# A change to a kernel

A Trainium2 kernel in raw Bass. Each change is traced through the code before it is run; then its result is given, and at the end why.

## The inputs

From the reference program:

~~~python
D_MODEL = 1024
BATCH = 1
SEQ = 256
DEPTH = 1
DEC_BATCH = 8
DEC_SEQ = 1
PAST_LEN = 2048
PAGE_SIZE = 128
N_META = 16
H_A = 4
DK_A = 128
DV_A = 128
D_A_K = H_A * DK_A
D_A_V = H_A * DV_A
H_B = 4
DK_B = 128
DV_B = 128
D_B_K = H_B * DK_B
D_B_V = H_B * DV_B
CONV_W = 4
D_CONV = 2 * D_B_K + D_B_V
CHUNK = 64
D_IN = 2 * D_A_K + 2 * D_A_V + D_CONV + 2 * H_B + D_B_V + 2 * D_MODEL
N_EXPERTS = 32
TOP_K = 4
D_FF = D_MODEL
SWIGLU_LIMIT = 7.0
SWIGLU_ALPHA = 1.702
MOE_BLOCK = 128
RMS_EPS = 1e-6
L2_EPS = 1e-6
kernel_name = "hgrn2_gdn_parallel_moe_step"
~~~

The reference program's inputs, by name, type and shape:

~~~text
x_prompt: float32 [1, 256, 1024]
x_sample: float32 [8, 1, 1024]
state_hgrn: float32 [1, 8, 4, 128, 128]
state_gdn: float32 [1, 8, 4, 128, 128]
state_conv: float32 [1, 8, 3, 1536]
meta_tokens: float32 [16, 1024]
lb_param: float32 [2, 512]
norm_mix: float32 [1, 1024]
w_in: float32 [1, 1024, 6152]
conv_w: float32 [1, 4, 1536]
a_log: float32 [1, 4]
dt_bias: float32 [1, 4]
hgrn_norm_w: float32 [1, 128]
gdn_norm_w: float32 [1, 128]
w_oa: float32 [1, 512, 1024]
w_ob: float32 [1, 512, 1024]
w_out: float32 [1, 1024, 1024]
norm_ffn: float32 [1, 1024]
w_router: float32 [1, 1024, 32]
b_router: float32 [1, 32]
w_gu: float32 [1, 32, 1024, 2048]
b_gu: float32 [1, 32, 2048]
w_down: float32 [1, 32, 1024, 1024]
b_down: float32 [1, 32, 1024]
norm_final: float32 [1024]
~~~

## The kernel

This version passes the check below. Parts that the changes do not touch are left out, as marked.

~~~python
import concourse.bass as bass
from concourse import mybir
from contextlib import ExitStack
F32 = mybir.dt.float32
BF16 = mybir.dt.bfloat16
I32 = mybir.dt.int32
U32 = mybir.dt.uint32
ALU = mybir.AluOpType
ACT = mybir.ActivationFunctionType
AX = mybir.AxisListType
RMS_EPS = 1e-6
L2_EPS = 1e-6
# ... lines 13 to 15 left out
def hybrid_decoder_step(nc, x_prompt, x_sample, state_hgrn, state_gdn, state_conv, meta_tokens, lb_param,
                        norm_mix, w_in, conv_w, a_log, dt_bias, hgrn_norm_w, gdn_norm_w, w_oa, w_ob, w_out,
                        norm_ffn, w_router, b_router, w_gu, b_gu, w_down, b_down, norm_final,
                        y_prompt, y_sample, hgrn_prompt, gdn_prompt, conv_prompt,
                        hgrn_sample, gdn_sample, conv_sample):
    _, SEQ, D = x_prompt.shape
    NS = x_sample.shape[0]
    NM = meta_tokens.shape[0]
    _, _, H, DK, DV = state_hgrn.shape
    CW = conv_w.shape[1]
    DC = state_conv.shape[3]
    NE = w_gu.shape[1]
    KT = D // 128
    FC = DC // 128
    LEAD = 16
    T = LEAD + NM + SEQ
    TP = 96
    NI = T // TP
    C = 32
    NCC = TP // C
    NCH = T // C
    TURN = [1, 2, 3, 4, 0, 5, 6, 7, 8]
    TURN_B = [1, 2, 3, 4, 5, 6, 7, 0, 8]
    HT = H * T
    CAP = 64
    NBX = NE + (T * TOP_K) // CAP
# ... lines 42 to 45 left out
    HF = D // 2
    AB0 = 4 * H * DK + DC
    WCH = 512
    NCHUNK = (w_in.shape[2] - 2 * H) // WCH
    NRING = 3
    Q_, F_, I_, G_, QB_, KB_, VB_, Z_, GA_, GB_ = 0, 4, 8, 12, 16, 20, 24, 28, 32, 40
    NFT = 48
    ORDER = [4, 5, 6, 0, 1, 2, 3, 7, 8, 9, 10, 11]
# ... lines 54 to 59 stand in the diff
    AHEAD = 4
    GU0 = 16
    ctx = ExitStack()
    with ctx:
        def sb(name, shape, dt=F32):
            return ctx.enter_context(nc.sbuf_tensor(name, shape, dt))
# ... lines 66 to 69 left out
        ring = sb("ring", [128, 12, 2048])
        proj = sb("proj", [128, NFT, T])
        states = sb("states", [128, NS * H, DV])
        x_tok = sb("x_tok", [TP, NI, D])
        feat = sb("feat", [128, KT, T])
        wide = sb("wide", [128, 3, HT])
        ident = sb("ident", [128, 128])
        ones = sb("ones", [128, 128])
        tri = sb("tri", [TP, NCC, C])
        causal = sb("causal", [128, C])
        strict = sb("strict", [128, C])
# ... lines 81 to 87 stand in the diff
        ringf = ring[:].rearrange("p s n -> p (s n)")
        win_buf = [ringf[:, 4096 * j:4096 * (j + 1)].rearrange("p (k n) -> p k n", k=KT) for j in range(NRING)]
        woa_sb = ringf[:, 0:4096].rearrange("p (k n) -> p k n", k=H)
        wob_sb = ringf[:, 4096:8192].rearrange("p (k n) -> p k n", k=H)
        wout_lo = ringf[:, 8192:12288].rearrange("p (k n) -> p k n", k=H)
        statesf = states[:].rearrange("p s n -> p (s n)")
        wout_hi = statesf.rearrange("p (k n) -> p k n", k=H)
        work = ringf[:, 12288:24576]
        def wk(at, n, parts=128):
            return work[0:parts, at:at + n]
        def chunk_rows(at):
            return wk(at, NCH * 128).rearrange("p (n d) -> p n d", n=NCH)
        def chunk_blocks(at):
            return wk(at, NCH * C).rearrange("p (n t) -> p n t", n=NCH)
        kdA, vtA, kbe, kdB, vb = (chunk_rows(at) for at in (0, 1152, 3072, 4608, 7296))
        PT, AT, LT, MT, XT = (chunk_blocks(at) for at in (2304, 2592, 8448, 8736, 9024))
        v_new, v_new0 = wk(9312, 128), wk(9440, 128)
        o_sb, v0, sq_out = (wk(5760 + 128 * j, 128) for j in range(3))
        NP = NI * NCC * H
        pairM = wk(9600, C * C, NP).rearrange("p (s t) -> p s t", s=C)
# ... lines 108 to 113 stand in the diff
        featf = feat[:].rearrange("p k t -> p (k t)")
        conv_new = work[96:96 + NS + 3, 9600:9600 + DC]
        decB = wide[:, 2, 1024:1024 + H * NI * NCC].rearrange("p (h c) -> p h c", h=H)
        xnT = proj[:, GA_:GA_ + KT, :]
        projf = proj[:].rearrange("p f t -> p (f t)")
        b_f32 = projf[0:3 * NE, 0:3 * D]
# ... lines 120 to 123 left out
        share = projf[:, 12832:12832 + T]
# ... lines 125 to 131 left out
        nfin_b = projf[0:TP, 7744:7744 + D]
        nffn_b = projf[0:TP, 11520:11520 + D]
        x2h = projf[0:TP, 3072:3072 + NI * D].rearrange("p (i d) -> p i d", i=NI)
        spA, spB = (wide[:, 2, 512 * j:512 * j + 512].rearrange("p (h v) -> p h v", h=H) for j in range(2))
        cv = [wk(3072 + 1536 * g, HT) for g in range(3)]
# ... lines 137 to 139 left out
        v_diag_A, v_diag_B = projf[:, 12672:13696], wk(0, 1024)
        st4 = states[:].rearrange("p (b h) v -> p b h v", h=H)
# ... lines 142 to 148 left out
        prmT = small(74)
# ... lines 150 to 155 left out
        ab = small(24, parts=TP).rearrange("p (i h) -> p i h", i=NI)
        gt, bt, Gt, Gl = (small(12, parts=TP).rearrange("p (i h) -> p i h", i=NI) for _ in range(4))
        alb, dtb = small(H, parts=TP), small(H, parts=TP)
        ss, rstd = small(NI, parts=TP), small(NI, parts=TP)
        conv_pack = small(FC * (NS + 3)).rearrange("p (f c) -> p f c", f=FC)
        smx, smy = (small(FC * NS).rearrange("p (f b) -> p f b", f=FC) for _ in range(2))
# ... lines 162 to 194 left out
        b3 = rsmall(3 * D // 2, parts=3 * NE).bitcast(BF16)
# ... lines 196 to 198 left out
        bank = lambda j: ps[:, j, :]
        pair_dram = dram("pair_dram", [NP, C, C])
        inv_dram = dram("inv_dram", [NP, C, C])
        sg = {name: sem(name) for name in """
            x_in0 x_in1 x_in2 prm_in buf_in ab_in par_in
            win_in0 win_in1 win_in2
            consts lead_zero  pairX_one
            x_summed x_normed x_turned feat_ready
              ptile_done bank_free
# ... lines 208 to 215 left out
            stA_in stB_in stA_decayed stB_decayed stA_outer stA_added stB_outer stB_added stA_stored stB_stored
# ... lines 217 to 219 left out
            x2_summed x2_normed x2_turned xTa_ready xTb_ready lg_done sel_made route_in nffn_in bias_in nfin_in
            route_consts top_exp rank_done cnt_done
            hot_built rows_picked rows_taken hotg_built share_turned
            gu_used down_used wait_passed xg_turned xg_ready sel_gu_ready sel_dn_ready b3_ready b3_less
            gate_clipped up_clipped sig_ready gu_mult hid_ready hid_turned hidT_ready y_ready
            share_ready comb_done comb_taken f_summed f_ready out_stored
             act_step pool_step dve_step
# ... lines 227 to 235 stand in the diff
            shared = sem(owner)
            mark.update({name: (shared, n + 1) for n, name in enumerate(names.split())})
        w_arrived = [sem(f"w_arrived{j}") for j in range(12)]
        class Steps:
# ... lines 240 to 245 left out
            def tell(self, ins, name, n=1):
                own, count = mark[name] if name in mark else (sg[name], n)
                ins.then_inc(own, 1)
                self.eng.wait_ge(own, count)
# ... lines 250 to 269 stand in the diff
                if n >= NRING:
                    sp.wait_ge(sg["ptile_done"], 4 * (n - NRING + 1))
                sp.dma_start(win_buf[n % NRING], w_in[0, :, col:col + WCH].rearrange("(k p) n -> p k n", p=128)) \
# ... lines 273 to 278 stand in the diff
                    .then_inc(sg["pair_stored"], 16)
            sp.wait_ge(sg["pair_stored"], 16 * H)
            sp.dma_start(pairM, pair_dram).then_inc(sg["pair_in"], 16)
            sp.wait_ge(sg["oA_done"], 5)
            sp.dma_start(hgrn_sample[0].rearrange("b h k v -> k (b h) v"), states[:]).then_inc(sg["stA_stored"], 16)
            sp.wait_ge(sg["stA_stored"], 16)
            sp.dma_start(states[:], state_gdn[0].rearrange("b h k v -> k (b h) v")).then_inc(sg["stB_in"], 16)
            win_load(NCHUNK - 1)
            sp.wait_ge(*mark["inv_ready"])
# ... lines 288 to 292 left out
            for n, (w, src, name) in enumerate(((woa_sb, w_oa[0], "woa_in"), (wob_sb, w_ob[0], "wob_in"),
                                                (wout_lo, w_out[0, 0:512, :], "wout_in"))):
                sp.wait_ge(sg["ptile_done"], NFT - 8 + 4 * n)
                sp.dma_start(w, src.rearrange("(k p) n -> p k n", p=128)).then_inc(sg[name], 16)
# ... lines 297 to 304 left out
            def gu_load(e, k):
                src = w_gu[0, e, 128 * k:128 * k + 128, :] if isinstance(e, int) else \
                    w_gu[0][bass.ds(e, 1), 128 * k:128 * k + 128, :].rearrange("a p n -> (a p) n")
                sp.dma_start(ring[:, k, :], src).then_inc(w_arrived[k], 16)
            def down_load(e, k):
                src = w_down[0, e, 256 * k:256 * k + 256, :] if isinstance(e, int) else \
                    w_down[0][bass.ds(e, 1), 256 * k:256 * k + 256, :].rearrange("a p n -> (a p) n")
                sp.dma_start(ring[:, KT + k, :].rearrange("p (j n) -> p j n", j=2),
                             src.rearrange("(j p) n -> p j n", p=128)).then_inc(w_arrived[KT + k], 16)
# ... lines 314 to 321 left out
            for k in range(4):
                sp.sem_inc(w_arrived[KT + k], 16)
# ... lines 324 to 336 left out
            with sp.Fori(2, NE - 1) as b:
# ... lines 338 to 341 left out
            sp.wait_ge(*mark["nb_ready"])
            nb = sp.value_load(nbi[0:1, 0:1], min_val=NE, max_val=NBX)
            with sp.If(nb > NE):
                with sp.Fori(NE - 1, nb - 1) as b:
# ... lines 346 to 352 left out
        def _(pool):
            L = Steps(pool, "pool_step")
            gp = nc.gpsimd
            gp.memset(x_tok[0:32, 0, :], 0.0).then_inc(sg["lead_zero"], 1)
            def masked(out, pattern, base, mult, op=ALU.is_ge, fill=0.0):
                L(gp.affine_select(out=out, in_=out, compare_op=op, fill=fill, base=base, pattern=pattern,
# ... lines 359 to 365 stand in the diff
            masked(tri[:], [[-C, NCC], [0, C]], 0, 1)
            L(gp.memset(diag[:], 0.0))
            L(gp.memset(lead[:], 1.0))
            for m, base in ((causal, 0), (strict, -1)):
                L(gp.memset(m[:], 1.0))
                for h in range(H):
                    masked(m[C * h:C * h + C], [[1, C]], base, -1)
            for h in range(H):
                masked(diag[C * h:C * h + C], [[-1, C]], 0, 1, ALU.not_equal, 1.0)
                masked(lead[C * h:C * h + C], [[0, 1]], -LEAD, 1)
            L(gp.memset(keep[:], 1.0))
            L(gp.memset(keep[:].rearrange("p (c t) -> p c t", t=C)[:, :, 0:1], 0.0))
            gp.sem_inc(sg["consts"], 1)
            pool.wait_ge(sg["x_turned"], NI)
            L(gp.memset(pairX, 0.0))
            gp.affine_select(out=pairX, in_=pairX, compare_op=ALU.not_equal, fill=1.0, base=0,
                             pattern=[[1, C], [-1, C]], channel_multiplier=0).then_inc(sg["pairX_one"], 1)
            pool.wait_ge(sg["stA_in"], 16)
            pool.wait_ge(*mark["a_fg"])
            for b in range(NS):
                L(gp.tensor_tensor(st4[:, b], st4[:, b], smf[:, :, b:b + 1].to_broadcast([128, H, DV]), ALU.mult))
            gp.sem_inc(sg["stA_decayed"], 1)
            pool.wait_ge(sg["bank_free"], 4 + NEARLY + 4)
            pool.wait_ge(sg["n_sig"], 1)
            flat4 = lambda g: proj[:, g:g + H, :].rearrange("p h t -> p (h t)")
            gp.tensor_tensor(flat4(G_), flat4(G_), flat4(F_), ALU.mult).then_inc(sg["silu_done"], 1)
            pool.wait_ge(sg["n_sig"], 2)
            gp.tensor_tensor(flat4(Z_), flat4(Z_), W1, ALU.mult).then_inc(sg["silu_done"], 1)
            pool.wait_ge(sg["stB_in"], 16)
            pool.wait_ge(sg["G_exps"], 2)
            for b in range(NS):
                L(gp.tensor_tensor(st4[:, b], st4[:, b], sbeg[:, :, b:b + 1].to_broadcast([128, H, DV]), ALU.mult))
            gp.sem_inc(sg["stB_decayed"], 1)
# ... lines 399 to 401 left out
            iot = lambda out, pattern, base, mult: L(gp.iota(out, pattern=pattern, base=base, channel_multiplier=mult,
# ... lines 403 to 409 left out
            L(gp.memset(eh3, 0.0))
            for q in range(3):
                masked(eh3[:, 0:NE], [[-1, NE]], -NE * q, 1, ALU.not_equal, 1.0)
            L(gp.memset(rank, 0.0))
            L(gp.memset(gate, 0.0))
            L(gp.memset(triT, 1.0))
            masked(triT, [[1, TP]], -1, -1)
            L(gp.memset(hole, 1.0))
            masked(hole, [[0, 1]], -NS, 1)
            masked(hole, [[0, 1]], LEAD - 1, -1)
            L(gp.memset(lower, -1.0))
            for q in range(2):
                masked(lower[:, q:q + 1], [[0, 1]], -NE * (q + 1), 1)
            gp.sem_inc(sg["route_consts"], 1)
            def pick(out, b, name):
                gp.tensor_copy(out, eh3[:, bass.ds(b, 1)].to_broadcast([3 * NE, CAP])).then_inc(sg[name], 1)
            pick(sel_gu, 0, "sel_gu_ready")
            pick(sel_dn, 0, "sel_dn_ready")
            gp.sem_inc(sg["sel_dn_ready"], AHEAD)
            pool.wait_ge(*mark["nb_ready"])
            nb = pool.value_load(nbi[0:1, 0:1], min_val=NE, max_val=NBX)
            with pool.Fori(1, nb) as b:
                pool.wait_ge(sg["gate_clipped"], AHEAD + b)
                pool.sem_inc(sg["wait_passed"], 1)
                pick(sel_gu, b, "sel_gu_ready")
                pool.wait_ge(sg["down_used"], DOWN0 + 4 * b - 3)
                pool.sem_inc(sg["wait_passed"], 1)
                pick(sel_dn, b, "sel_dn_ready")
        @block.tensor
        def _(pe):
            mm = nc.tensor.matmul
# ... lines 441 to 474 stand in the diff
                if k0 == 0:
                    pe.wait_ge(sg["bank_free"], 4 + n - (n < ONE_BANK))
                for k in range(k0, k1):
                    last = mm(bank(7 if n >= ONE_BANK else 6 + n % 2)[:, 0:T],
                              win_buf[n // 4 % NRING][:, k, 128 * (n % 4):128 * (n % 4) + 128],
                              feat[:, k, :], start=k == 0, stop=k == KT - 1)
                if k1 == KT:
                    last.then_inc(sg["ptile_done"], 1)
            def project(n0, n1):
                for n in range(n0, n1):
                    project_part(n, 0, KT)
            def turn_tokens(b0, src):
                for n in range(NCH):
                    for h in range(H):
                        last = mm(psf[C * h:C * h + C, 512 * b0 + DV * n:512 * b0 + DV * n + DV],
# ... lines 490 to 496 stand in the diff
            for g in range(2):
                pe.wait_ge(sg["sq_ready"], g + 1)
                if g:
                    pe.wait_ge(sg["vA_taken"], 1)
                at0 = 512 * 3 * (1 - g)
                for n in range(0, HT, 512):
# ... lines 503 to 508 stand in the diff
            for h in range(H):
                for i in range(NI):
                    mm(bank(i)[:, TP * h:TP * h + TP], gt[:, i, h:h + 1].to_broadcast([TP, 128]), tri2, start=True, stop=True)
                mm(bank(0)[:, H * TP + NS * h:H * TP + NS * h + NS], gt[:, 0, h:h + 1].to_broadcast([TP, 128]),
                   ident[0:TP, 0:NS], start=True, stop=True)
            for i in range(NI):
                for h in range(H):
                    last = mm(bank(i)[C * h:C * h + C, 512 - TP:512], gt[:, i, h:h + 1].to_broadcast([TP, C]), tri2,
                              start=True, stop=True)
            last.then_inc(mark["bcast_done"][0], 1)
            pe.wait_ge(*mark["conv_packed"])
# ... lines 520 to 526 stand in the diff
                for h in range(H):
                    last = mm(bank(3)[C * h:C * h + C, C * n:C * n + C], proj[:, F_ + h, C * n:C * n + C],
                              wideh(0)[:, h, C * n:C * n + C], start=True, stop=True)
            last.then_inc(mark["scA_done"][0], 1)
            project(30, 31)
            pe.wait_ge(*mark["G_taken"])
# ... lines 533 to 535 left out
            for n in range(NCH):
                for h in range(H):
                    last = mm(psf[C * h:C * h + C, 2 * C * n:2 * C * n + 2 * C], proj[:, KB_ + h, C * n:C * n + C],
                              qk[:, h, :, C * n:C * n + C], start=True, stop=True)
            last.then_inc(mark["scB_done"][0], 1)
            for i in range(NI):
                for h in range(H):
                    last = mm(bank(2)[C * h:C * h + C, TP * i:TP * i + TP], bt[:, i, h:h + 1].to_broadcast([TP, C]),
                              ident[0:TP, 0:TP], start=True, stop=True)
            last.then_inc(mark["beta_done"][0], 1)
            project(31, 32)
            pe.wait_ge(*mark["kA_ready"])
            pe.wait_ge(*mark["PT_ready"])
            turn_tokens(3, Q_).then_inc(sg["kA_turned"], 1)
            project(32, 33)
            pe.wait_ge(*mark["stA_packed"])
# ... lines 552 to 556 left out
            def sample_outer(r, keys, v_diag):
                for h in range(H):
                    last = mm(bank(h), keys[rows[h], 0, :], v_diag[rows[h], 512 * r:512 * r + 512], start=True, stop=True)
# ... lines 560 to 581 left out
            def turnA(j):
# ... lines 583 to 585 left out
                tr(bank(5)[:, 0:128], o_sb, ident[:]).then_inc(sg["oA_turned"], 1)
            pe.wait_ge(sg["kB_taken"], 1)
            pe.wait_ge(sg["vB_taken"], 1)
            pe.wait_ge(*mark["stA_diag"])
            pe.wait_ge(*mark["stA_packed"])
# ... lines 591 to 619 left out
            last.then_inc(mark["wT_done"][0], 1)
# ... lines 621 to 628 left out
            def turnB(j):
# ... lines 630 to 632 left out
                if j == 2:
                    pe.wait_ge(*mark["stB_delta"])
                tr(bank(6)[:, 0:128], o_sb, ident[:]).then_inc(sg["oB_turned"], 1)
            def fill(n, second):
                if n < 4:
                    project_part(ONE_BANK + n, 4 * second, 4 * second + 4)
                elif n < 8:
                    m = 2 * (n - 4) + second
                    if m == 0:
                        pe.wait_ge(sg["bank_free"], 4 + NFT)
# ... lines 643 to 648 left out
            for n in range(NCH):
                j = TURN_B.index(n) if n else 0
                if n:
                    pe.wait_ge(sg["stateB_upd"], H * n)
                    if n == 1:
                        pe.wait_ge(sg["wT_taken"], 1)
                        pe.wait_ge(*mark["qdec_ready"])
# ... lines 656 to 678 left out
                if n == 3:
                    pe.wait_ge(sg["stB_decayed"], 1)
                    pe.wait_ge(*mark["stB_packed"])
                    pe.wait_ge(sg["gB_done"], 2)
                    sample_read(6, True).then_inc(mark["stB_kS"][0], 1)
                if n in (4, 5):
                    pe.wait_ge(sg["stateB_upd"], H * (n + 1))
                    pe.wait_ge(*mark["stB_diag"])
# ... lines 687 to 717 left out
            def logits(i):
                if i == 0:
                    pe.wait_ge(*mark["w_rt_ready"])
# ... lines 721 to 767 left out
            def turn_rows(b):
                pe.wait_ge(sg["rows_taken"], b + 1)
                pe.sem_inc(sg["wait_passed"], 1)
# ... lines 771 to 784 left out
            def turn_hid(b):
                pe.wait_ge(sg["hid_ready"], AHEAD + b + 1)
                pe.sem_inc(sg["wait_passed"], 1)
# ... lines 788 to 832 left out
            for name in ("share_turned", "hid_turned"):
                pe.sem_inc(sg[name], AHEAD)
            pe.sem_inc(sg["gu_used"], GU0)
            pe.sem_inc(sg["down_used"], DOWN0)
            pe.sem_inc(sg["comb_taken"], COMB0)
# ... lines 838 to 844 left out
            pe.wait_ge(*mark["nb_ready"])
            nb = pe.value_load(nbi[0:1, 0:1], min_val=NE, max_val=NBX)
            with pe.Fori(1, nb - 2) as b:
# ... lines 848 to 859 left out
            pe.wait_ge(sg["y_ready"], AHEAD + nb + 1)
            for i in range(NI):
                combine(6 * nb + COMB0 - 6, i)
        @block.scalar
# ... lines 864 to 879 stand in the diff
            L(f(lbt, lbt, ACT.Exp))
            L.tell(f(omlb, omlb, ACT.Exp), "lb_exp")
            act.wait_ge(*mark["g_pre"])
            L(f(Gl, Gl, ACT.Exp))
            L.tell(f(Gl, Gl, ACT.Ln, bias=1.0), "g_exp")
            L.tell(f(bt, ab[:, :, H:2 * H], ACT.Sigmoid), "beta_sig")
# ... lines 886 to 890 left out
            def inverse_root(out, src, done, n, scale=1.0):
                L(f(out, src, ACT.Ln, scale=scale, bias=epsb[:, 0:1]))
                L.tell(f(out, out, ACT.Exp, scale=-0.5), done, n)
            def tile_bank(n):
                return 4 + n % 4 if n < NEARLY else 6 + n % 2 if n < ONE_BANK else 7
            def take_tiles(n0, n1):
                for n in range(n0, n1):
                    act.wait_ge(sg["ptile_done"], n + 1)
                    f(proj[:, 4 * ORDER[n // 4] + n % 4, :], bank(tile_bank(n))[:, 0:T], ACT.Copy) \
                        .then_inc(sg["bank_free"], 1)
            with act.Fori(0, FC // 4) as it:
                for m in range(4):
                    act.wait_ge(sg["ptile_done"], 4 * it + m + 1)
                    f(proj[:, bass.ds(4 * it + (QB_ + m), 1), :], bank(4 + m)[:, 0:T].rearrange("p (a t) -> p a t", a=1),
                      ACT.Copy).then_inc(sg["bank_free"], 1)
            take_tiles(12, 16)
            conv_sigmoid(0)
            act.wait_ge(sg["bank_free"], 4 + 16)
# ... lines 909 to 911 left out
            act.wait_ge(sg["bank_free"], 4 + 20)
            L.tell(f(wideh(1), group(F_), ACT.Sigmoid), "a_sig", 2)
            L.tell(f(wideh(2), group(F_), ACT.Sigmoid, scale=-1.0), "a_sig", 3)
# ... lines 915 to 922 left out
            act.wait_ge(sg["x_turned"], NI)
            L.tell(f(vtA, by_chunk(psf[:, 0:NCH * DV]), ACT.Copy), "vA_taken", 1)
            act.wait_ge(*mark["a_fg"])
# ... lines 926 to 931 left out
            act.wait_ge(*mark["a_diff"])
# ... lines 933 to 935 left out
            act.wait_ge(*mark["bcast_done"])
# ... lines 937 to 940 left out
            act.wait_ge(*mark["conv_turned"])
# ... lines 942 to 945 left out
            act.wait_ge(*mark["lt_diff"])
# ... lines 947 to 949 left out
            act.wait_ge(*mark["a_kdiff"])
# ... lines 951 to 954 left out
            act.wait_ge(*mark["scA_done"])
            act.wait_ge(sg["bank_free"], 4 + NEARLY + 8)
# ... lines 957 to 970 left out
            act.wait_ge(*mark["wT_done"])
# ... lines 972 to 986 left out
            act.dma_start(gdn_sample[0].rearrange("b h k v -> k (b h) v"), states[:]).then_inc(sg["stB_stored"], 16)
            act.wait_ge(sg["bank_free"], 4 + NFT)
            L.tell(f(proj[:, GB_:NFT, :], proj[:, GB_:NFT, :], ACT.Sigmoid), "gates_sig", 2)
            act.wait_ge(sg["gB_done"], NCH)
            for p in range(3):
                act.dma_start(b_f32[NE * p:NE * p + NE, 0:2 * D], b_gu[0]).then_inc(sg["bias_in"], 16)
                act.dma_start(b_f32[NE * p:NE * p + NE, 2 * D:3 * D], b_down[0]).then_inc(sg["bias_in"], 16)
            act.dma_start(br_b, b_router.to_broadcast([TP, NE])).then_inc(sg["route_in"], 16)
            act.wait_ge(sg["merged_ready"], KT)
            act.dma_start(nffn_b, norm_ffn.to_broadcast([TP, D])).then_inc(sg["nffn_in"], 16)
            act.dma_start(nfin_b, norm_final.rearrange("(a d) -> a d", a=1).to_broadcast([TP, D])).then_inc(sg["nfin_in"], 16)
# ... lines 998 to 1017 left out
            act.wait_ge(*mark["top_diff"])
            L.tell(f(ge, ge, ACT.Exp), "top_exp")
            act.sem_inc(sg["y_ready"], AHEAD + 1)
            act.sem_inc(sg["hidT_ready"], AHEAD)
# ... lines 1022 to 1024 left out
            def sigmoid(b):
                act.wait_ge(sg["gate_clipped"], AHEAD + b + 1)
                f(hid_s, hid_g, ACT.Sigmoid, scale=SWIGLU_ALPHA).then_inc(sg["sig_ready"], 1)
# ... lines 1028 to 1038 left out
            act.wait_ge(*mark["nb_ready"])
            nb = act.value_load(nbi[0:1, 0:1], min_val=NE, max_val=NBX)
            with act.Fori(1, nb - 2) as b:
# ... lines 1042 to 1052 left out
            L(f(smx[:, 0, 0:1], epsb[:, 0:1], ACT.Sqrt))
            for i in range(NI):
                act.wait_ge(sg["comb_taken"], 6 * nb + COMB0 + 2 * i - 4)
                L(f(x2h[:, i, :], x_tok[:, i, :], ACT.Square, accum_out=ss[:, i:i + 1]))
                L.tell(f(rstd[:, i:i + 1], ss[:, i:i + 1], ACT.Sqrt, scale=1.0 / D, bias=epsb[0:TP, 0:1]), "f_summed", i + 1)
            for i in range(NI):
                act.wait_ge(sg["f_ready"], i + 1)
                if i == 0:
                    act.dma_start(y_sample[:, 0, :], x_tok[0:NS, 0, :]).then_inc(sg["out_stored"], 16)
                    act.dma_start(y_prompt[0, 0:TP - 32, :], x_tok[32:TP, 0, :]).then_inc(sg["out_stored"], 16)
                else:
                    act.dma_start(y_prompt[0, TP * i - 32:TP * i + 64, :], x_tok[:, i, :]).then_inc(sg["out_stored"], 16)
            act.wait_ge(sg["out_stored"], 16 * (NI + 1))
            act.wait_ge(sg["conv_stored"], 48)
        @block.vector
        def _(dve):
            L = Steps(dve, "dve_step")
            v = nc.vector
            tt, ts, stt = v.tensor_tensor, v.tensor_scalar, v.scalar_tensor_tensor
# ... lines 1072 to 1104 stand in the diff
            L(tt(Gt, ab[:, :, 0:H], dtb3, ALU.add))
            L(ts(gt, Gt, 0.0, None, ALU.max))
            L(ts(Gl, Gt, -1.0, None, ALU.mult))
            L.tell(tt(Gl, Gt, Gl, ALU.min), "g_pre")
            dve.wait_ge(sg["g_exp"], 1)
            L(tt(gt, gt, Gl, ALU.add))
            L(tt(gt, gt, alb3, ALU.mult))
# ... lines 1112 to 1117 stand in the diff
            L.tell(v.tensor_copy(conv_pack[:, :, NS:NS + 3], raw[:, :, T - 3:T]), "conv_packed")
            cw = lambda j: prmT[:, 16 + FC * j:16 + FC * j + FC].rearrange("p (f o) -> p f o", o=1).to_broadcast([128, FC, NS])
            L(tt(smx, conv_pack[:, :, 0:NS], cw(CW - 1), ALU.mult))
            for j in range(CW - 1):
                L(tt(smy, bufT[:, :, :, j], cw(j), ALU.mult))
                L(tt(smx, smx, smy, ALU.add))
            for g in range(3):
                cvg = cv[g].rearrange("p (h t) -> p h t", h=H)
                L(v.memset(cvg[:, :, NS:LEAD], 0.0))
                L(v.tensor_copy(cvg[:, :, 0:NS], smx[:, H * g:H * g + H, :]))
                for h in range(H):
                    fi = H * g + h
                    L(ts(cvg[:, h, LEAD:T], raw[:, fi, LEAD:T], prmT[:, 16 + FC * (CW - 1) + fi:17 + FC * (CW - 1) + fi],
                         None, ALU.mult))
                    for s in range(1, CW):
                        w = prmT[:, 16 + FC * (CW - 1 - s) + fi:17 + FC * (CW - 1 - s) + fi]
                        L(stt(out=cvg[:, h, LEAD + s:T], in0=raw[:, fi, LEAD:T - s], scalar=w, in1=cvg[:, h, LEAD + s:T],
                              op0=ALU.mult, op1=ALU.add))
                dve.sem_inc(sg["conv_out"], 1)
# ... lines 1137 to 1141 left out
            for h in range(H):
                L(ts(wideh(1)[:, h, :], wideh(1)[:, h, :], omlb[:, h:h + 1], lbt[:, h:h + 1], ALU.mult, ALU.add))
            L(tt(wideh(2), wideh(2), omlb.rearrange("p (h o) -> p h o", o=1).to_broadcast([128, H, T]), ALU.mult))
            L(v.tensor_copy(smf, wideh(1)[:, :, 0:NS]))
            L(v.tensor_copy(smk, wideh(2)[:, :, 0:NS]))
            L.tell(v.tensor_copy(smq, group(Q_)[:, :, 0:NS]), "a_fg")
# ... lines 1148 to 1152 left out
            L.tell(tt(chunked(flat(F_)), chunked(W1), chunked(W1)[:, :, C // 2 - 1:C // 2].to_broadcast([128, NN, C]),
# ... lines 1154 to 1169 left out
            dve.wait_ge(*mark["bcast_done"])
            dve.wait_ge(sg["G_exps"], 2)
            L.tell(v.tensor_copy(LT.rearrange("p (i n) t -> p i (n t)", i=NI), ps[:, 0:NI, 512 - TP:512]), "G_taken")
# ... lines 1173 to 1191 left out
            L.tell(v.tensor_copy(group(Q_)[:, :, 0:NS], smk), "kA_ready")
            dve.wait_ge(*mark["scA_done"])
            L.tell(tt(PT, blocks(bank(3)[:, 0:T]), masks(causal), ALU.mult), "PT_ready")
            dve.wait_ge(*mark["scB_done"])
# ... lines 1196 to 1199 left out
            dve.wait_ge(*mark["beta_done"])
# ... lines 1201 to 1205 left out
            L.tell(v.tensor_copy(zq_diag, smq), "stA_packed")
# ... lines 1207 to 1281 left out
            dve.sem_inc(mark["inv_ready"][0], 1)
            gate_A(NCH - 1)
            L.tell(v.tensor_copy(zq_diag, gmk), "stB_packed")
# ... lines 1285 to 1303 left out
            def gate_oa(m):
# ... lines 1305 to 1307 left out
                tt(proj[:, GA_ + m, :], bank(7)[:, 0:T], proj[:, GA_ + m, :], ALU.mult).then_inc(sg["oa_gated"], 1)
            for n in range(NCH):
# ... lines 1310 to 1318 left out
                if n == 3:
                    dve.wait_ge(*mark["stB_kS"])
                    L.tell(tt(v0, v0, bank(6)[:, 0:DV], ALU.subtract), "stB_delta")
                    L(tt(v_diag_B.rearrange("p (b v) -> p b v", b=NS), spread(v0), per_sample(pick_beta), ALU.mult))
                    L.tell(v.tensor_copy(zq_diag, gmq), "stB_diag")
# ... lines 1324 to 1377 left out
            dve.wait_ge(sg["route_in"], 32)
# ... lines 1379 to 1389 left out
            def build_hot(b):
                tt(hot, iota_s[:, 0:CAP].rearrange("p (o s) -> p o s", o=1).to_broadcast([TP, NI, CAP]),
                   rank[:, :, bass.ds(b, 1)].to_broadcast([TP, NI, CAP]), ALU.is_equal).then_inc(sg["hot_built"], 1)
# ... lines 1393 to 1401 left out
            for name in ("hotg_built", "hid_ready", "gate_clipped"):
                dve.sem_inc(sg[name], AHEAD)
            dve.sem_inc(sg["share_ready"], AHEAD + 1)
            dve.sem_inc(sg["comb_done"], 4 * NI)
            dve.sem_inc(sg["up_clipped"], 1)
# ... lines 1407 to 1446 left out
            L.tell(v.tensor_copy(nbi, nblk), "nb_ready")
            nb = dve.value_load(nbi[0:1, 0:1], min_val=NE, max_val=NBX)
            def hidden(b, more=True):
                dve.wait_ge(sg["gu_used"], GU0 + KT * b + KT)
                ts(hid_g, bank(0), SWIGLU_LIMIT, None, ALU.min).then_inc(sg["gate_clipped"], 1)
                ts(hid_u, bank(1), SWIGLU_LIMIT, -SWIGLU_LIMIT, ALU.min, ALU.max).then_inc(sg["up_clipped"], 1)
# ... lines 1453 to 1461 left out
            def take_share(b):
                dve.wait_ge(sg["share_turned"], AHEAD + b + 1)
                v.tensor_copy(share, bank(7)[:, 0:T]).then_inc(sg["share_ready"], 1)
# ... lines 1465 to 1525 left out
~~~

## The check

Each version is built for the chip and then run in the instruction-level simulator with its race detector on. The run must end, and the outputs must be finite and agree with the reference within bounds. A version can fail by a data race, a semaphore race, a deadlock, NaN or inf, wrong values, a read of memory that it has not written, or a refusal by the build. The simulator fills memory that was never written with NaN and refuses most reads of bytes that still belong to an earlier tile.

## Change 1, to the kernel above

~~~diff
--- before.py
+++ after.py
@@ -54,6 +54,7 @@
     FILL = (33, 34, 35, 36, 37, 38, 39, 40, 41, 42)
     ONE_BANK = 44
     NEARLY = 24
+    X_ORDER = (1, 2, 0)
     SMALL = 888
     DOWN0 = 16
     COMB0 = 26
@@ -81,7 +82,6 @@
         diag = sb("diag", [128, C])
         lead = sb("lead", [128, 1])
         keep = sb("keep", [128, T], BF16)
-        w_ab = sb("w_ab", [128, KT, 2 * H])
         w_rt = sb("w_rt", [128, KT, NE])
         sm = sb("sm", [128, SMALL])
         epsb = sb("epsb", [128, 1])
@@ -108,6 +108,9 @@
         pairX = wk(10624, C * C, NP).rearrange("p (s t) -> p s t", s=C)
         pairW = wk(11648, 256, NP)
         prm_rows = wk(4608, 128, 74)
+        w_ab = wk(4736, KT * C).rearrange("p (k c) -> p k c", k=KT)
+        ab_rows = wk(5040, T)
+        diag_x = wk(5328, NI * TP, TP).rearrange("p (i t) -> p i t", i=NI)
         bufT = wk(11904, FC * NS * (CW - 1)).rearrange("p (f b j) -> p f b j", f=FC, b=NS)
         xh = wk(0, NI * D, TP).rearrange("p (i d) -> p i d", i=NI)
         buf_rows = wk(3072, DC, NS * (CW - 1))
@@ -227,9 +230,9 @@
         """.split()}
         mark = {}
         for owner, names in (("vector_mark", """
-                prm_ready w_rt_ready lb_diff ab_taken g_pre g_ready conv_packed a_fg a_diff G_taken lt_diff a_kdiff stA_diag kA_ready PT_ready MT_ready stA_packed qdec_ready inv_ready stB_packed stB_delta stB_diag top_diff nb_ready
+                eps_ready prm_ready lb_diff ab_copied ab_taken buf_taken g_pre g_ready w_rt_ready conv_packed a_fg a_diff G_taken lt_diff a_kdiff stA_diag kA_ready PT_ready MT_ready stA_packed qdec_ready inv_ready stB_packed stB_delta stB_diag top_diff nb_ready
                 """), ("tensor_mark", """
-                prm_turned ab_done bcast_done conv_turned scA_done scB_done beta_done wT_done stB_kS
+                prm_turned ab_rows_done ab_done buf_turned bcast_done conv_turned scA_done scB_done beta_done wT_done stB_kS
                 """), ("scalar_mark", """
                 lb_exp a_ln a_expb conv_rows a_kexp
                 """)):
@@ -250,20 +253,12 @@
         block = ctx.enter_context(nc.Block())
         @block.sync
         def _(sp):
-            sp.dma_start(prm_rows[0:KT, :], norm_mix.rearrange("l (k p) -> (l k) p", p=128)).then_inc(sg["prm_in"], 16)
-            sp.dma_start(prm_rows[8:16, :], lb_param.rearrange("r (h p) -> (r h) p", p=128)).then_inc(sg["prm_in"], 16)
-            sp.dma_start(prm_rows[16:64, :], conv_w.rearrange("l j (f p) -> (l j f) p", p=128)).then_inc(sg["prm_in"], 16)
-            sp.dma_start(prm_rows[64:65, :], hgrn_norm_w).then_inc(sg["prm_in"], 16)
-            sp.dma_start(prm_rows[65:66, :], gdn_norm_w).then_inc(sg["prm_in"], 16)
-            sp.dma_start(prm_rows[66:74, :], norm_ffn.rearrange("l (k p) -> (l k) p", p=128)).then_inc(sg["prm_in"], 16)
             sp.dma_start(x_tok[:, 1, :], x_prompt[0, 64:160, :]).then_inc(sg["x_in1"], 16)
             sp.dma_start(x_tok[:, 2, :], x_prompt[0, 160:256, :]).then_inc(sg["x_in2"], 16)
             sp.wait_ge(sg["lead_zero"], 1)
             sp.dma_start(x_tok[0:NS, 0, :], x_sample[:, 0, :]).then_inc(sg["x_in0"], 16)
             sp.dma_start(x_tok[LEAD:LEAD + NM, 0, :], meta_tokens).then_inc(sg["x_in0"], 16)
             sp.dma_start(x_tok[LEAD + NM:TP, 0, :], x_prompt[0, 0:64, :]).then_inc(sg["x_in0"], 16)
-            sp.dma_start(buf_rows, state_conv[0].rearrange("b j d -> (b j) d")).then_inc(sg["buf_in"], 16)
-            sp.dma_start(w_ab[:], w_in[0, :, AB0:AB0 + 2 * H].rearrange("(k p) n -> p k n", p=128)).then_inc(sg["ab_in"], 16)
             def win_load(n):
                 c = ORDER[n]
                 col = WCH * c + (2 * H if WCH * c >= AB0 else 0)
@@ -273,6 +268,13 @@
                     .then_inc(sg[f"win_in{n % NRING}"], 16)
             for n in range(NCHUNK - 1):
                 win_load(n)
+                if n == 0:
+                    sp.dma_start(w_ab[:, :, 0:2 * H], w_in[0, :, AB0:AB0 + 2 * H].rearrange("(k p) n -> p k n", p=128)) \
+                        .then_inc(sg["ab_in"], 16)
+                    sp.dma_start(buf_rows, state_conv[0].rearrange("b j d -> (b j) d")).then_inc(sg["buf_in"], 16)
+                if n == 2:
+                    sp.dma_start(states[:], state_hgrn[0].rearrange("b h k v -> k (b h) v")).then_inc(sg["stA_in"], 16)
+                    sp.dma_start(w_rt[:], w_router[0].rearrange("(k p) n -> p k n", p=128)).then_inc(sg["route_in"], 16)
             sp.wait_ge(*mark["MT_ready"])
             for h in range(H):
                 sp.dma_start(pair_dram[NCH * h:NCH * h + NCH].rearrange("q s t -> s q t"), MT[C * h:C * h + C]) \
@@ -359,7 +361,8 @@
                                    channel_multiplier=mult))
             L(gp.memset(ident[:], 0.0))
             masked(ident[:], [[-1, 128]], 0, 1, ALU.not_equal, 1.0)
-            L(gp.memset(epsb[:], RMS_EPS))
+            gp.sem_inc(sg["consts"], 1)
+            L(gp.memset(w_ab[:, :, 2 * H:C], 0.0))
             L(gp.memset(ones[:], 1.0))
             L(gp.memset(tri[:], 1.0))
             masked(tri[:], [[C, NCC], [1, C]], 0, -1)
@@ -441,34 +444,44 @@
             tr = nc.tensor.transpose
             pe.wait_ge(sg["consts"], 1)
             pe.wait_ge(sg["prm_in"], 96)
-            pe.wait_ge(sg["buf_in"], 16)
-            tr(bank(0)[:, 0:74], prm_rows[0:74, :], ident[0:74, 0:74])
-            for f in range(FC):
-                last = tr(bank(1)[:, 24 * f:24 * f + 24], buf_rows[:, 128 * f:128 * f + 128], ident[0:24, 0:24])
-            last.then_inc(mark["prm_turned"][0], 1)
-            for i in range(NI):
-                pe.wait_ge(sg["x_normed"], i + 1)
+            tr(bank(0)[:, 0:74], prm_rows[0:74, :], ident[0:74, 0:74]).then_inc(mark["prm_turned"][0], 1)
+            for p, i in enumerate(X_ORDER):
+                pe.wait_ge(sg["x_normed"], p + 1)
                 for k in range(KT):
-                    last = tr(bank(2 + 2 * i + k // 4)[:, TP * (k % 4):TP * (k % 4) + TP], xh[:, i, 128 * k:128 * k + 128],
-                              ident[0:TP, 0:TP])
+                    last = mm(bank(2 + 2 * i + k // 4)[:, TP * (k % 4):TP * (k % 4) + TP], x_tok[:, i, 128 * k:128 * k + 128],
+                              diag_x[:, i, :], start=True, stop=True)
                 last.then_inc(sg["x_turned"], 1)
             pe.wait_ge(sg["feat_ready"], 2 * NI)
             pe.wait_ge(*mark["prm_ready"])
+            def early_tile(n):
+                if n % 4 == 0:
+                    pe.wait_ge(sg[f"win_in{n // 4 % NRING}"], 16 * (n // 4 // NRING + 1))
+                pe.wait_ge(sg["bank_free"], n + 1)
+                for k in range(KT):
+                    last = mm(bank(4 + n % 4)[:, 0:T], win_buf[n // 4 % NRING][:, k, 128 * (n % 4):128 * (n % 4) + 128],
+                              feat[:, k, :], start=k == 0, stop=k == KT - 1)
+                last.then_inc(sg["ptile_done"], 1)
+            for n in range(3):
+                early_tile(n)
             pe.wait_ge(sg["ab_in"], 16)
+            for a in range(2):
+                for g in range(4):
+                    last = mm(bank(0)[C * g:C * g + C, 0:T], w_ab[:, 2 * g + a, :], feat[:, 2 * g + a, :],
+                              start=a == 0, stop=a == 1)
+            last.then_inc(mark["ab_rows_done"][0], 1)
+            early_tile(3)
+            pe.wait_ge(sg["consts"], 2)
+            pe.wait_ge(*mark["ab_copied"])
             for i in range(NI):
-                for k in range(KT):
-                    last = mm(bank(0)[0:TP, 8 * i:8 * i + 8], feat[:, k, TP * i:TP * i + TP], w_ab[:, k, :],
-                              start=k == 0, stop=k == KT - 1)
+                last = mm(bank(1)[0:TP, 8 * i:8 * i + 8], ab_rows[:, TP * i:TP * i + TP], diag[:, 0:2 * H],
+                          start=True, stop=True)
             last.then_inc(mark["ab_done"][0], 1)
-            with pe.Fori(0, NEARLY // (4 * NRING)) as it:
-                for j in range(NRING):
-                    pe.wait_ge(sg[f"win_in{j}"], 16 * (it + 1))
-                    for m in range(4):
-                        pe.wait_ge(sg["bank_free"], 12 * it + (4 * j + m) + 1)
-                        for k in range(KT):
-                            last = mm(bank(4 + m)[:, 0:T], win_buf[j][:, k, 128 * m:128 * m + 128], feat[:, k, :],
-                                      start=k == 0, stop=k == KT - 1)
-                        last.then_inc(sg["ptile_done"], 1)
+            pe.wait_ge(sg["buf_in"], 16)
+            for f in range(FC):
+                last = tr(bank(2)[:, 24 * f:24 * f + 24], buf_rows[:, 128 * f:128 * f + 128], ident[0:24, 0:24])
+            last.then_inc(mark["buf_turned"][0], 1)
+            for n in range(4, NEARLY):
+                early_tile(n)
             def project_part(n, k0, k1):
                 if n % 4 == 0 and k0 == 0:
                     pe.wait_ge(sg[f"win_in{n // 4 % NRING}"], 16 * (n // 4 // NRING + 1))
@@ -490,7 +503,7 @@
                                   proj[:, src + h, C * n:C * n + C], ident[:], start=True, stop=True)
                 return last
             project(24, 26)
-            pe.wait_ge(*mark["ab_taken"])
+            pe.wait_ge(*mark["buf_taken"])
             pe.wait_ge(sg["bank_free"], 4 + NEARLY)
             turn_tokens(0, I_).then_inc(sg["vA_turned"], 1)
             project(26, 28)
@@ -503,6 +516,7 @@
                     e = min(n + 512, HT)
                     last = mm(psf[:, at0 + n:at0 + e], ones[:], cv[g][:, n:e], start=True, stop=True)
                 last.then_inc(sg["l2_done"], 1)
+            project(28, 29)
             pe.wait_ge(sg["l2_root"], 2)
             pe.wait_ge(*mark["g_ready"])
             tri2 = tri[:].rearrange("p a b -> p (a b)")
@@ -520,7 +534,7 @@
             for f in range(FC):
                 last = tr(bank(3 + f // 4)[0:NS + 3, 128 * (f % 4):128 * (f % 4) + 128], conv_pack[:, f, :], ident[:])
             last.then_inc(mark["conv_turned"][0], 1)
-            project(28, 30)
+            project(29, 30)
             pe.wait_ge(sg["scA_ops"], 2)
             pe.wait_ge(*mark["conv_rows"])
             for n in range(NCH):
@@ -864,16 +878,21 @@
         def _(act):
             L = Steps(act, "act_step")
             f = nc.scalar.activation
+            act.dma_start(prm_rows[0:KT, :], norm_mix.rearrange("l (k p) -> (l k) p", p=128)).then_inc(sg["prm_in"], 16)
+            act.dma_start(prm_rows[8:16, :], lb_param.rearrange("r (h p) -> (r h) p", p=128)).then_inc(sg["prm_in"], 16)
+            act.dma_start(prm_rows[16:64, :], conv_w.rearrange("l j (f p) -> (l j f) p", p=128)).then_inc(sg["prm_in"], 16)
+            act.dma_start(prm_rows[64:65, :], hgrn_norm_w).then_inc(sg["prm_in"], 16)
+            act.dma_start(prm_rows[65:66, :], gdn_norm_w).then_inc(sg["prm_in"], 16)
+            act.dma_start(prm_rows[66:74, :], norm_ffn.rearrange("l (k p) -> (l k) p", p=128)).then_inc(sg["prm_in"], 16)
             act.dma_start(alb, a_log.to_broadcast([TP, H])).then_inc(sg["par_in"], 16)
             act.dma_start(dtb, dt_bias.to_broadcast([TP, H])).then_inc(sg["par_in"], 16)
-            act.dma_start(states[:], state_hgrn[0].rearrange("b h k v -> k (b h) v")).then_inc(sg["stA_in"], 16)
-            act.dma_start(w_rt[:], w_router[0].rearrange("(k p) n -> p k n", p=128)).then_inc(sg["route_in"], 16)
+            act.wait_ge(*mark["eps_ready"])
+            L(f(smx[:, 0, 0:1], epsb[:, 0:1], ACT.Sqrt))
+            for p, i in enumerate(X_ORDER):
+                act.wait_ge(sg[f"x_in{i}"], 16 if i else 48)
+                L(f(xh[:, i, :], x_tok[:, i, :], ACT.Square, accum_out=ss[:, i:i + 1]))
+                L.tell(f(rstd[:, i:i + 1], ss[:, i:i + 1], ACT.Sqrt, scale=1.0 / D, bias=epsb[0:TP, 0:1]), "x_summed", p + 1)
             act.dma_start(conv_sample[0, :, 0:CW - 2, :], state_conv[0, :, 1:CW - 1, :]).then_inc(sg["conv_stored"], 16)
-            for i, n in enumerate((48, 16, 16)):
-                act.wait_ge(sg[f"x_in{i}"], n)
-                L(f(xh[:, i, :], x_tok[:, i, :], ACT.Square, accum_out=ss[:, i:i + 1]))
-            act.wait_ge(sg["consts"], 1)
-            L.tell(f(rstd, ss, ACT.Sqrt, scale=1.0 / D, bias=epsb[0:TP, 0:1]), "x_summed")
             act.wait_ge(sg["par_in"], 32)
             L(f(alb, alb, ACT.Exp))
             act.wait_ge(*mark["lb_diff"])
@@ -1072,33 +1091,36 @@
             group = lambda g: proj[:, g:g + H, :]
             flat = lambda g: proj[:, g:g + H, :].rearrange("p h t -> p (h t)")
             last_dim = lambda a: a.rearrange("p i (h o) -> p i h o", o=1)
+            L.tell(v.memset(epsb[:], RMS_EPS), "eps_ready")
             dve.wait_ge(*mark["prm_turned"])
-            L(v.tensor_copy(prmT, bank(0)[:, 0:74]))
-            L.tell(v.tensor_copy(bufT.rearrange("p f b j -> p (f b j)"), bank(1)[:, 0:288]), "prm_ready")
-            dve.wait_ge(sg["route_in"], 16)
-            L.tell(tt(w_rt[:], w_rt[:], prmT[:, 66:74].rearrange("p (k o) -> p k o", o=1).to_broadcast([128, KT, NE]), ALU.mult),
-                   "w_rt_ready")
+            L.tell(v.tensor_copy(prmT, bank(0)[:, 0:74]), "prm_ready")
+            dve.wait_ge(sg["consts"], 1)
+            for p, i in enumerate(X_ORDER):
+                dve.wait_ge(sg["x_summed"], p + 1)
+                L(v.reciprocal(rstd[:, i:i + 1], rstd[:, i:i + 1]))
+                L.tell(ts(diag_x[:, i, :], ident[0:TP, 0:TP], rstd[:, i:i + 1], None, ALU.mult), "x_normed", p + 1)
+            for p, i in enumerate(X_ORDER):
+                dve.wait_ge(sg["x_turned"], p + 1)
+                for j in range(2):
+                    src = bank(2 + 2 * i + j)[:, 0:4 * TP].rearrange("p (k t) -> p k t", k=4)
+                    w = prmT[:, 4 * j:4 * j + 4].rearrange("p (k o) -> p k o", o=1).to_broadcast([128, 4, TP])
+                    L.tell(tt(feat[:, 4 * j:4 * j + 4, TP * i:TP * i + TP], src, w, ALU.mult), "feat_ready", 2 * p + j + 1)
+            dve.sem_inc(sg["bank_free"], 4)
+            dve.wait_ge(sg["consts"], 2)
             L(tt(lbt, prmT[:, 8:12], prmT[:, 12:16], ALU.max))
             L(tt(omlb, prmT[:, 12:16], lbt, ALU.subtract))
             L.tell(tt(lbt, prmT[:, 8:12], lbt, ALU.subtract), "lb_diff")
-            dve.wait_ge(sg["x_summed"], 1)
-            L(v.reciprocal(rstd, rstd))
-            for i in range(NI):
-                L.tell(ts(xh[:, i, :], x_tok[:, i, :], rstd[:, i:i + 1], None, ALU.mult), "x_normed", i + 1)
-            for i in range(NI):
-                dve.wait_ge(sg["x_turned"], i + 1)
-                for j in range(2):
-                    src = bank(2 + 2 * i + j)[:, 0:4 * TP].rearrange("p (k t) -> p k t", k=4)
-                    w = prmT[:, 4 * j:4 * j + 4].rearrange("p (k o) -> p k o", o=1).to_broadcast([128, 4, TP])
-                    L.tell(tt(feat[:, 4 * j:4 * j + 4, TP * i:TP * i + TP], src, w, ALU.mult), "feat_ready", 2 * i + j + 1)
-            dve.sem_inc(sg["bank_free"], 4)
             dve.wait_ge(*mark["lb_exp"])
             L(tt(smx[:, 0, 0:H], lbt, omlb, ALU.add))
             L(v.reciprocal(smx[:, 0, 0:H], smx[:, 0, 0:H]))
             L(tt(lbt, lbt, smx[:, 0, 0:H], ALU.mult))
             L(ts(omlb, lbt, -1.0, 1.0, ALU.mult, ALU.add))
+            dve.wait_ge(*mark["ab_rows_done"])
+            L.tell(v.tensor_copy(ab_rows, bank(0)[:, 0:T]), "ab_copied")
             dve.wait_ge(*mark["ab_done"])
-            L.tell(v.tensor_copy(ab, bank(0)[0:TP, 0:24].rearrange("p (i h) -> p i h", i=NI)), "ab_taken")
+            L.tell(v.tensor_copy(ab, bank(1)[0:TP, 0:24].rearrange("p (i h) -> p i h", i=NI)), "ab_taken")
+            dve.wait_ge(*mark["buf_turned"])
+            L.tell(v.tensor_copy(bufT.rearrange("p f b j -> p (f b j)"), bank(2)[:, 0:288]), "buf_taken")
             dve.wait_ge(sg["par_in"], 32)
             dtb3 = dtb.rearrange("p (o h) -> p o h", o=1).to_broadcast([TP, NI, H])
             alb3 = alb.rearrange("p (o h) -> p o h", o=1).to_broadcast([TP, NI, H])
@@ -1112,6 +1134,9 @@
             L(ts(gt, gt, -1.0, None, ALU.mult))
             dve.wait_ge(sg["beta_sig"], 1)
             dve.sem_inc(mark["g_ready"][0], 1)
+            dve.wait_ge(sg["route_in"], 16)
+            L.tell(tt(w_rt[:], w_rt[:], prmT[:, 66:74].rearrange("p (k o) -> p k o", o=1).to_broadcast([128, KT, NE]), ALU.mult),
+                   "w_rt_ready")
             dve.wait_ge(sg["bank_free"], 4 + FC)
             raw = proj[:, QB_:QB_ + FC, :]
             L(v.tensor_copy(conv_pack[:, :, 0:NS], raw[:, :, 0:NS]))
~~~

### Trace

1. Hunks in order.
- `X_ORDER = (1, 2, 0)` is added.
- The tensor `w_ab` is dropped and becomes a view of `work` at 4736. New views are `ab_rows` at 5040 and `diag_x` at 5328.
- The mark lists are rewritten.
- sp loses the parameter loads. It loads `w_ab` and `buf_rows` after win 0, and `states` and `w_rt` after win 2.
- Pool signals `consts` after `ident`, then clears columns 8:32 of `w_ab`. `epsb` leaves Pool.
- PE scales x through `diag_x` and runs tiles 0-3 around a split ab product in banks 0 and 1. Buffer transposes go to bank 2, and tile 28 moves.
- Act takes the parameter loads and a root per x block.
- Vector sets `epsb`, builds `diag_x`, copies the ab results, and scales `w_rt` later.

2. Geometry. T = 16+16+256 = 288, NI = 3, KT = 8, C = 32, FC = 12. `prm_rows` is 4608..4736, `w_ab` 4736..4992, `ab_rows` 5040..5328, and `diag_x` 5328..5616. `buf_rows` is 3072..4608 and `xh` 0..3072. None of these overlap. `cv[1]` covers 4608..5760 and so reuses four of them. Vector writes it only after waiting for `prm_turned`, the three `x_turned`, `ab_rows_done` and `ab_done`, which are the last readers. `cv[0]` over `buf_rows` follows `buf_turned`.

3. Do the mark positions match the issue order? Vector issues eps 1, prm 2, lb_diff 3, ab_copied 4, ab_taken 5, buf_taken 6, g_pre 7, g_ready 8, w_rt 9, conv_packed 10, the same as its list. PE issues prm_turned 1, ab_rows_done 2, ab_done 3, buf_turned 4, bcast_done 5, also as listed.

4. x path, p=0, i=1. Act waits `x_in1` 16, squares into `xh`, takes the root and signals `x_summed` 1. Vector waits for it and for `consts` 1, which covers `ident`, then writes `diag_x[:,1]` and signals `x_normed` 1. PE multiplies stationary `x_tok` [96,128] by moving [96,96], giving x transposed and scaled, into banks 4 and 5. p=1 uses banks 6 and 7. p=2, i=0, waits 48 and uses banks 2 and 3. `feat_ready` runs 1..6, and PE waits for 6. The zeroed rows 8:16 of block 0 get a finite root through eps. `epsb` is ordered by `eps_ready`, and the scratch root into `smx` precedes the Vector use through `x_summed` and `lb_exp`.

5. Is the split ab product right arithmetically? For a=0 then 1, g=0..3 writes partitions 32g..32g+31 of bank 0 from k = 2g+a. Each g has its own quadrant. Does a start in one quadrant clear another's bits? The Trainium skill's PSUM page says a first matmul clears the whole bank only on quadrants that it writes, so the four sums survive. `diag[32g+c, c] = 1`, so `ab_rows` transposed times `diag[:, 0:8]` sums the four groups into [96,8]. Bank 0 was freed by `prm_ready`.

6. Who writes every byte that this product reads? The stationary operand is `w_ab[:, 2 * g + a, :]`, all 32 columns. The DMA writes `w_ab[:, :, 0:2 * H]`, columns 0:8, and signals `ab_in`. Columns 8:32 come only from `L(gp.memset(w_ab[:, :, 2 * H:C], 0.0))` on Pool, which stands after the first `gp.sem_inc(sg["consts"], 1)`. The second increment comes after `keep`.

7. Which waits does PE hold before that matmul? They are `consts` 1, `prm_in` 96, `x_normed` 1..3, `feat_ready` 6, `prm_ready`, `win_in0` 16, `bank_free` 1..3 and `ab_in` 16. The wait `pe.wait_ge(sg["consts"], 2)` stands after `early_tile(3)`, behind the read. Could another one carry the memset indirectly?
- `x_normed` and `feat_ready` come from Vector, whose only `consts` wait by then is 1. Its `dve.wait_ge(sg["consts"], 2)` follows `dve.sem_inc(sg["bank_free"], 4)`.
- `bank_free` up to 3 is met by that same increment of 4.
- Act, feeding `x_summed`, waits only for `eps_ready` and the x loads.
- sp waits only for `lead_zero`, which Pool signals before `ident`.

All Pool signals on the path precede the memset, so nothing orders the memset of columns 8:32 with the PE read. In likely timing the memset finishes first and the values are right, but the accesses remain unordered.

8. Does the own-step wait inside `L` help? It holds Pool's following instruction until the memset completes. It tells PE nothing, because PE sees only `consts`, whose first increment is earlier.

9. Deadlock among the moved early tiles? Tiles 0..3 need `bank_free` 1..4, given by Vector. Tile 4 needs 5, so Act must take tile 0, after `g_pre`. Vector reaches `g_pre` after `ab_done` and `buf_turned`, both issued by PE before tile 4. `lb_diff` needs `consts` 2, which Pool reaches freely. No cycle appears here.

10. Tile 28, moved before `l2_root`, uses bank 6. The l2 sums occupy banks 3-5 and 0-2. It waits for `bank_free` 4+28-1 = 31, so tiles through 26 must be taken. Where Act takes tiles 24 to 26 is in omitted lines, so a cycle there cannot be decided.

11. Banks and loads. `buf_turned` writes bank 2 after all `feat_ready`, and `turn_tokens(0, I_)` over banks 0-2 waits for `buf_taken`. `bufT` at 11904..12192 clears `pairW`, which ends at 11904. `route_in` 16 can only be the `w_rt` load, since the bias load follows `gB_done`, which Vector reaches later. `states` has one load before the `stA_in` wait.

12. Weighing. One fault stands on the printed lines. PE reads the padding columns of `w_ab` with only `consts` 1 behind it, while the Pool memset lies between `consts` 1 and 2. No other semaphore path joins them. The race detector objects even where the memset finishes first. The forecast is a data race between the Pool memset and the ab matmul, met ahead of the undecided tile 28 question.

Verdict before the run: it fails with a data race (chance of passing: 8 in 100).

### Result

The version failed with a data race.

~~~text
RaceCondition: Single-core race (core 0)
READ(ring) without proper synchronization with prior op WRITE(ring) which is Pool instruction #9, but this READ is only synchronized with Pool instructions through #8.
Prior Instruction I-603 :  PL Memset out=[dt.float32@ring_set+17032:[[24576, 128], [32, 8], [1, 24]]] mode=Const constant=0  update:S[pool_step]++1
Current Instruction I-868 :  PE Matmult wait:S[ab_in]>=16 out=[dt.float32@ps_set:[[4096, 32], [1, 288]]] in=[dt.float32@feat_set:[[2304, 128], [1, 288]], dt.float32@ring_set+17024:[[24576, 128], [1, 32]]] start_tensor_calc=True stop_tensor_calc=False tile_size=(128, 32) tile_position=(0, 0) 
~~~

## Trying a fix

Steps 6 and 7 found this fault. Pool instruction #9 is the `w_ab` padding memset: 12288 + 4736 + 8 = 17032. The `Matmult` reads 32 columns from 17024 with Pool known only through #8. PE needs `consts` 2 before that product; moving its existing wait keeps the early `ident` signal.

~~~diff
--- before.py
+++ after.py
@@ -464,4 +464,5 @@
             for n in range(3):
                 early_tile(n)
+            pe.wait_ge(sg["consts"], 2)
             pe.wait_ge(sg["ab_in"], 16)
             for a in range(2):
@@ -471,5 +472,4 @@
             last.then_inc(mark["ab_rows_done"][0], 1)
             early_tile(3)
-            pe.wait_ge(sg["consts"], 2)
             pe.wait_ge(*mark["ab_copied"])
             for i in range(NI):
~~~

Pool raises `consts` to 2 only after its own-step waits have covered the memset, so all eight reads of `w_ab` are ordered, and `diag` stays covered for the later product. Pool waits for no other engine before that increment, so the earlier wait closes no cycle, and no count changes. What remains is the undecided position of tile 28, whose bank is freed in left-out Act lines, and any race hidden behind this one. A pass is likely. Chance of passing: 83 in 100.

The patched version passed the check.

The pass confirms that an earlier `consts` 2 orders the padding clear before the ab product, and that tile 28 meets no deadlock in the simulator; the patched version was not run on a chip. The patch cures the fault and keeps the change. It gives up the ab product's and tile 3's freedom to run before Pool's later tables are set. Raising the first `consts` after the clear is another place, untested.

## Why change 1 failed

A read of an operand needs an order after every writer of its bytes, padding included, and a count raised before a write says nothing of it. The rule comes from the message; the Trainium skill's architecture page likewise calls unsynchronised concurrent access to the same memory a hazard. Before the change, `w_ab` was a tensor of its own with 2 * H columns, all filled by one load, so `ab_in` 16 sufficed.

Harm on a chip is unclear (not run). The padding lands in rows 8 to 31 of each group, which `diag[:, 0:2 * H]` multiplies by zero, so stale bytes vanish as long as their products and sums stay finite; NaN or inf could spoil the result.

The trace in hindsight. The forecast of the trace was right, and steps 6 and 7 decided it.

Step 10 rested on left-out lines ("cannot be decided"). The patched version keeps tile 28 in its new place and passes, so that doubt and the deadlock question of step 9 are settled for the simulator. Its pass also agrees with the quadrant argument of step 5. The trace stopped short of noting that the zeros of `diag` cancel finite padding.

To carry over. When an operand is widened with padding that another engine clears, and one signal is split into two counts, check that the reader's wait is for a count raised after the clearing and stands before the first read of the full width.
